# A change to a kernel

A Trainium2 kernel in Tile for eight cores. Each change is traced through the code before it is run; then its result is given, and at the end why.

## The reference

~~~python
import jax, jax.numpy as jnp
from jax import lax
import numpy as np
D_MODEL = 1024
BATCH = 1
SEQ = 2048
DEPTH = 1
CHUNK = 64
HEAD_DIM = 64
CONV_GROUPS = 8
CONV_DIM = CONV_GROUPS * HEAD_DIM
RWKV_HEADS = 8
RWKV_DIM = RWKV_HEADS * HEAD_DIM
MIX_DIM = CONV_DIM + RWKV_DIM
CONV_K = 3
DECAY_RANK = 64
ICLR_RANK = 64
GATE_RANK = 160
D_FF = 2816
RWKV_COLS = 3 * RWKV_DIM + DECAY_RANK + ICLR_RANK + GATE_RANK
IN_COLS = 3 * CONV_DIM + RWKV_COLS
RMS_EPS = 1e-6
GN_EPS = HEAD_DIM * 1e-5
kernel_name = 'hybrid_shortconv_rwkv7_convffn_block'
def _rms_norm(z, g):
    zf = z.astype(jnp.float32)
    zf = zf * lax.rsqrt(jnp.mean(zf * zf, axis=-1, keepdims=True) + RMS_EPS)
    return (zf * g.astype(jnp.float32)).astype(z.dtype)
def _causal_dwconv(z, w):
    c = z.shape[-1]
    return lax.conv_general_dilated(
        z, w[:, None, :].astype(z.dtype), window_strides=(1,),
        padding=[(CONV_K - 1, 0)], dimension_numbers=('NWC', 'WIO', 'NWC'),
        feature_group_count=c)
def _token_shift(z):
    return jnp.pad(z[:, :-1], ((0, 0), (1, 0), (0, 0)))
def _wkv7(r, decay, k, v, kk, a):
    b, t, h, n = r.shape
    n_chunks = t // CHUNK
    def to_chunks(z):
        return z.reshape(b, n_chunks, CHUNK, h, n).transpose(1, 2, 0, 3, 4)
    def step(S, inp):
        r_t, w_t, k_t, v_t, kk_t, a_t = inp
        sa = jnp.einsum('bhvk,bhk->bhv', S, -kk_t)
        S = (S * w_t[:, :, None, :] + sa[..., None] * (kk_t * a_t)[:, :, None, :]
             + v_t[..., None] * k_t[:, :, None, :])
        return S, jnp.einsum('bhvk,bhk->bhv', S, r_t)
    def chunk_step(S, inp):
        return lax.scan(step, S, inp)
    S0 = jnp.zeros((b, h, n, n), jnp.float32)
    xs = tuple(to_chunks(z) for z in (r, decay, k, v, kk, a))
    _, y = lax.scan(chunk_step, S0, xs)
    return y.transpose(2, 0, 1, 3, 4).reshape(b, t, h, n)
def _head_group_norm(y, wgt, bias):
    mu = jnp.mean(y, axis=-1, keepdims=True)
    var = jnp.mean(jnp.square(y - mu), axis=-1, keepdims=True)
    yn = (y - mu) * lax.rsqrt(var + GN_EPS)
    b, t, h, n = y.shape
    return yn.reshape(b, t, h * n) * wgt.astype(jnp.float32) + bias.astype(jnp.float32)
def _token_mixer(xn, w_in, conv_a_w, shift_mu, w0, w2, a0, a2, g2, k_k, k_a, r_k,
                 lnx_w, lnx_b, w_out):
    b, t, _ = xn.shape
    p = jnp.einsum('btd,de->bte', xn, w_in)
    gB, gC, hA = jnp.split(p[..., :3 * CONV_DIM], 3, axis=-1)
    y_a = gC * _causal_dwconv(gB * hA, conv_a_w)
    q = p[..., 3 * CONV_DIM:]
    q = q + (_token_shift(q) - q) * shift_mu
    splits = np.cumsum([RWKV_DIM, RWKV_DIM, RWKV_DIM, DECAY_RANK, ICLR_RANK]).tolist()
    r, k, v, wd, ad, gd = jnp.split(q, splits, axis=-1)
    wdf = wd.astype(jnp.float32)
    w_log = -jax.nn.softplus(-(w0.astype(jnp.float32)
                               + jnp.tanh(wdf) @ w2.astype(jnp.float32))) - 0.5
    decay = jnp.exp(-jnp.exp(w_log))
    a = jax.nn.sigmoid(a0 + ad @ a2)
    g = jax.nn.sigmoid(gd) @ g2
    heads = lambda z: z.astype(jnp.float32).reshape(b, t, RWKV_HEADS, HEAD_DIM)
    pheads = lambda z: z.astype(jnp.float32).reshape(RWKV_HEADS, HEAD_DIM)
    r4, k4, v4, a4, d4 = heads(r), heads(k), heads(v), heads(a), heads(decay)
    kk = k4 * pheads(k_k)
    kk = kk / jnp.maximum(jnp.linalg.norm(kk, axis=-1, keepdims=True), 1e-12)
    k4 = k4 * (1.0 + (a4 - 1.0) * pheads(k_a))
    y = _wkv7(r4, d4, k4, v4, kk, a4)
    y_b = _head_group_norm(y, lnx_w, lnx_b)
    bonus = jnp.sum(r4 * k4 * r_k.astype(jnp.float32), axis=-1, keepdims=True) * v4
    y_b = (y_b + bonus.reshape(b, t, RWKV_DIM)).astype(xn.dtype) * g
    return jnp.einsum('bte,ed->btd', jnp.concatenate([y_a, y_b], axis=-1), w_out)
def _channel_mixer(hn, w_up, ffn_conv_w, ffn_conv_b, w_down):
    f = jnp.einsum('btd,df->btf', hn, w_up)
    f = _causal_dwconv(f, ffn_conv_w) + ffn_conv_b
    gate, up = jnp.split(f, 2, axis=-1)
    return jnp.einsum('btf,fd->btd', jax.nn.gelu(gate) * up, w_down)
def setup_float32(seed: int = 0) -> dict:
    key = jax.random.key(0)
    ks = iter(jax.random.split(key, 32))
    nrm = lambda shape, s: jax.random.normal(next(ks), shape, jnp.float32) * s
    L = DEPTH
    return {
        'x': jax.random.normal(next(ks), (BATCH, SEQ, D_MODEL), jnp.float32),
        'pre_mix_g': 1.0 + nrm((L, D_MODEL), 0.02),
        'w_in': nrm((L, D_MODEL, IN_COLS), D_MODEL ** -0.5),
        'conv_a_w': nrm((L, CONV_K, CONV_DIM), 0.5),
        'shift_mu': jax.random.uniform(next(ks), (L, RWKV_COLS), jnp.float32),
        'w0': jax.random.uniform(next(ks), (L, RWKV_DIM), jnp.float32, -6.0, 0.0),
        'w2': nrm((L, DECAY_RANK, RWKV_DIM), 0.1),
        'a0': nrm((L, RWKV_DIM), 0.1),
        'a2': nrm((L, ICLR_RANK, RWKV_DIM), ICLR_RANK ** -0.5),
        'g2': nrm((L, GATE_RANK, RWKV_DIM), GATE_RANK ** -0.5),
        'k_k': 0.85 + nrm((L, RWKV_DIM), 0.02),
        'k_a': 1.0 + nrm((L, RWKV_DIM), 0.02),
        'r_k': nrm((L, RWKV_HEADS, HEAD_DIM), 0.1),
        'lnx_w': 1.0 + nrm((L, RWKV_DIM), 0.02),
        'lnx_b': nrm((L, RWKV_DIM), 0.01),
        'w_out': nrm((L, MIX_DIM, D_MODEL), MIX_DIM ** -0.5),
        'post_mix_g': 1.0 + nrm((L, D_MODEL), 0.02),
        'pre_ffn_g': 1.0 + nrm((L, D_MODEL), 0.02),
        'w_up': nrm((L, D_MODEL, 2 * D_FF), D_MODEL ** -0.5),
        'ffn_conv_w': nrm((L, CONV_K, 2 * D_FF), 0.5),
        'ffn_conv_b': nrm((L, 2 * D_FF), 0.01),
        'w_down': nrm((L, D_FF, D_MODEL), D_FF ** -0.5),
        'post_ffn_g': 1.0 + nrm((L, D_MODEL), 0.02),
    }
def reference_float32(x, pre_mix_g, w_in, conv_a_w, shift_mu, w0, w2, a0, a2, g2, k_k, k_a, r_k,
              lnx_w, lnx_b, w_out, post_mix_g, pre_ffn_g, w_up, ffn_conv_w, ffn_conv_b,
              w_down, post_ffn_g):
    h = x
    for l in range(DEPTH):
        mix = _token_mixer(_rms_norm(h, pre_mix_g[l]), w_in[l], conv_a_w[l], shift_mu[l],
                           w0[l], w2[l], a0[l], a2[l], g2[l], k_k[l], k_a[l], r_k[l],
                           lnx_w[l], lnx_b[l], w_out[l])
        h = h + _rms_norm(mix, post_mix_g[l])
        ffn = _channel_mixer(_rms_norm(h, pre_ffn_g[l]), w_up[l], ffn_conv_w[l],
                             ffn_conv_b[l], w_down[l])
        h = h + _rms_norm(ffn, post_ffn_g[l])
    return h
_drawn_inputs = setup_float32
def setup_float32(seed=0):
    import zlib
    import numpy as np
    out = dict(_drawn_inputs(seed))
    spreads = {}
    factors = {'w2': 3.252,
     'a0': 3.448,
     'k_k': 15.791,
     'k_a': 5.65,
     'lnx_w': 6.178,
     'lnx_b': 29.639,
     'post_mix_g': 3.467,
     'pre_ffn_g': 3.44,
     'ffn_conv_b': 5.976,
     'post_ffn_g': 17.191}
    for name, (base, spread) in spreads.items():
        noise = np.random.default_rng([zlib.crc32(name.encode()), seed]).standard_normal(out[name].shape)
        drawn = base * np.exp(spread * noise) if base else spread * noise
        out[name] = __import__('jax').numpy.asarray(drawn.astype(out[name].dtype))
    for name, factor in factors.items():
        out[name] = (out[name] * factor).astype(out[name].dtype)
    return out
def setup_inputs():
    return {k: jnp.asarray(v).astype(jnp.bfloat16) for k, v in setup_float32(0).items()}
def reference(**inputs):
    out = reference_float32(**{k: v.astype(jnp.float32) for k, v in inputs.items()})
    return jax.tree.map(lambda v: v.astype(jnp.bfloat16), out)
~~~

## The kernel

This version passes the check below. Parts that the changes do not touch are left out, as marked.

~~~python
import numpy as np
import ml_dtypes
import concourse.bass as bass
from concourse import mybir
from concourse.replica_groups import get_cc_xor_peer_info
BF = mybir.dt.bfloat16
F32 = mybir.dt.float32
ACT = mybir.ActivationFunctionType
ALU = mybir.AluOpType
NCORE = 8
TOK = 256
NIN = 260
NM = 258
LN2 = 0.6931471805599453
def input_shard_spec():
    return {}
C_ID, C_IST, C_CST, C_BON, C_MA, C_MR, C_MP, C_SC, C_ONE, C_END = (
    0, 128, 192, 256, 384, 448, 512, 576, 832, 960)
def _consts():
    c = np.zeros((128, C_END), np.float32)
    c[:, C_ID:C_ID + 128] = np.eye(128)
    i64 = np.eye(64)
# ... lines 23 to 34 left out
def _pidtab():
    tb = np.zeros((8, 128, 17), np.float32)
    for p in range(8):
        tb[p, :, 0] = float(p > 0)
        tb[p, :, 1 + p] = 1.0
        if p > 0:
            tb[p, :, 9 + p - 1] = 1.0
    return tb.reshape(8 * 128, 17)
def kernel(tc, ins, outs):
    nc = tc.nc
    out = outs[0]
    V, S, G, P = nc.vector, nc.scalar, nc.gpsimd, nc.tensor
    cst_d = nc.inline_tensor(_consts(), name="cst_tab")
    pid_d = nc.inline_tensor(_pidtab(), name="pid_tab")
    def mm(o, l, r, start=True, stop=True):
        mm.last = P.matmul(o, l, r, start=start, stop=stop, skip_group_check=True)
        return mm.last
    def bc(ap, n):
        return ap.unsqueeze(2).to_broadcast(list(ap.shape) + [n])
# ... lines 54 to 59 left out
    A = mid.enter_context(tc.sbuf_pool(name="A", bufs=1))
# ... lines 61 to 65 left out
    x_tm = [A0.tile([128, 1024], BF, name=f"x_tm{i}") for i in range(2)]
    x_h = A0.tile([4, 1024], BF, name="x_h")
    pm = pers.tile([128, 17], F32, name="pm")
    cst = pers.tile([128, C_END], BF, name="cst")
    par1 = pers.tile([128, 128], BF, name="par1")
    par = pers.tile([128, 128], BF, name="par")
    V.memset(par1[:], 0.0)
    V.memset(par[:], 0.0)
    first = S.preload_act_table_set("natural_log_exp_and_others")
# ... lines 75 to 85 left out
    w2p = pers.tile([128, 512], BF, name="w2p")
    a2p = pers.tile([128, 512], BF, name="a2p")
    g2a = pers.tile([128, 512], BF, name="g2a")
    g2b = pers.tile([32, 512], BF, name="g2b")
    V.memset(w2p[64:128, :], 0.0)
    V.memset(a2p[0:64, :], 0.0)
    def prow(eng, t, base, row, name, src, n):
        eng.dma_start(out=t[row:row + n, :], in_=src.rearrange("(n p) -> n p", p=128))
        off[name] = base + row
# ... lines 95 to 104 left out
    def wload(src, shape, pool=wpool, tag="w", bufs=8):
        t = pool.tile([128, 4096], BF, name="wslot", tag=tag, bufs=bufs)
        n = shape[0] * shape[1]
        v = t[:, 0:n].rearrange("p (a b) -> p a b", b=shape[1])
        nc.sync.dma_start(out=v, in_=src)
        return v
    w_in = ins["w_in"][0].rearrange("(k p) c -> p k c", p=128)
    WL = wload(w_in[:, :, 3072:3360], (8, 288))
# ... lines 113 to 120 left out
    def late(src):
        t = wpool.tile([128, 4096], BF, name="wslot", tag="w", bufs=8)
        v = t[:].rearrange("p (a b) -> p a b", b=512)
        wgate.append((v, src))
        return v
# ... lines 126 to 129 left out
    WO = [late(w_o[:, :, i * 512:(i + 1) * 512]) for i in range(2)]
# ... lines 131 to 135 left out
    pf = pers.tile([128, 80], F32, name="pf")
    pd = pers.tile([128, 64], F32, name="pd")
    fc = pers.tile([128, 176], F32, name="fc")
    xT = pers.tile([128, 8, NM], BF, name="xT")
    yT = pers.tile([128, 8, NM], BF, name="yT")
    every = pers.tile([128, 8, 528], BF, name="every")
    mine = pers.tile([128, 528], BF, name="mine")
    ohI = pers.tile([128, 16, 64], BF, name="ohI")
    def PF(name, i):
        return pf[:, off[name] + i:off[name] + i + 1]
    def pm_tile(name="mmp"):
        return psA.tile([128, 512], F32, name=name, tag="ps", bufs=8)
    def pw_tile(name="wkp"):
        return psA.tile([128, 512], F32, name=name, tag="ps", bufs=8)
    xnT = A.tile([128, 8, NIN], BF, name="xnT")
    rkb = A.tile([128, 4, 128], BF, name="rkb")
    sqs = A0.tile([128, 1024], BF, name="sqs")
    xn = [A0.tile([128, 1024], BF, name=f"xn{i}") for i in range(2)]
    xm = A0.tile([4, 1024], BF, name="xm")
    eps_r = pers.tile([128, 1], F32, name="eps_r")
    V.memset(eps_r[:], 1e-6)
    def AF(*args, **kw):
        with tc.issue_after(first.ins):
            return S.activation(*args, **kw)
    pt = psA.tile([128, 32], BF, name="pt", tag="ps", bufs=8)
# ... lines 161 to 164 left out
    tph = psA.tile([128, 8, 4], BF, name="tph", tag="ps", bufs=8)
    for k in range(8):
        P.transpose(tph[:, k, :], xm[:, k * 128:(k + 1) * 128], ident[0:4, 0:4])
    xhT = A0.tile([128, 8, 4], F32, name="xhT")
    V.tensor_copy(xhT[:], tph[:])
    xhq = A0.tile([128, 8, 4], BF, name="xhq")
# ... lines 171 to 174 left out
    rh = A0.tile([128, 8], F32, name="rh")
    with tc.manual_schedule(engines={mybir.EngineType.Activation}):
        for i in range(2):
            s1 = A0.tile([128, 4], F32, name=f"s1_{i}")
# ... lines 179 to 189 left out
    def xT_part(i):
        for hf in range(2):
            tp = psA.tile([128, 4, 128], BF, name="tp", tag="ps", bufs=8)
            for k in range(4):
                kk_ = hf * 4 + k
                P.transpose(tp[:, k, :], x_tm[i][:, kk_ * 128:(kk_ + 1) * 128], ident)
            V.tensor_copy(xT[:, hf * 4:hf * 4 + 4, 2 + i * 128:130 + i * 128], tp[:])
    def xnT_part(i):
        for hf in range(2):
            tp = psA.tile([128, 4, 128], BF, name="tp", tag="ps", bufs=8)
            for k in range(4):
                kk_ = hf * 4 + k
                P.transpose(tp[:, k, :], xn[i][:, kk_ * 128:(kk_ + 1) * 128], ident)
            V.tensor_tensor(xnT[:, hf * 4:hf * 4 + 4, 4 + i * 128:132 + i * 128], tp[:],
                            bc(pf[:, hf * 4:hf * 4 + 4], 128), ALU.mult)
# ... lines 205 to 211 left out
    def proj(w, c0, n):
        ps = pm_tile()
        for k in range(8):
            last = mm(ps[0:n, 0:NIN], w[:, k, c0:c0 + n], xnT[:, k, :], k == 0, k == 7)
        proj.last = last
        return ps
    def shifted(w, c0, n, mi, dst, dve=False, pool=False):
        ps = proj(w, c0, n)
        t = A1.tile([128, NM], BF, name="sh", tag="sh", bufs=4)
# ... lines 221 to 224 left out
        if pool:
            u_ = A1.tile([128, NM], BF, name="shp", tag="shp", bufs=2)
# ... lines 227 to 231 left out
    def gate_act(fn, o, i_, **kw):
        with tc.issue_after(tload.ins):
            tanhs.append(S.activation(o, i_, fn, **kw))
    manual = contextlib.ExitStack()
    manual.enter_context(tc.manual_schedule(engines={mybir.EngineType.PE}))
    lo = A1.tile([128, NM], BF, name="lo")
    shifted(WL, 0, 128, 12, lo[:])
    gate_mm = proj.last
    gdq = [A1.tile([128, NM], BF, name="gdq0"), A1.tile([32, NM], BF, name="gdq1")]
# ... lines 241 to 244 left out
    sz = A1.tile([128, 4, TOK], F32, name="sz")
    sa = A1.tile([128, 4, NM], BF, name="sa")
    g = A.tile([128, 4, NM], BF, name="g")
# ... lines 248 to 256 left out
    with contextlib.ExitStack() as st_:
        for t_ in tanhs:
            st_.enter_context(tc.issue_after(t_.ins))
        lnexp = S.preload_act_table_set("natural_log_exp_and_others")
    def AE(*args, **kw):
        with tc.issue_after(lnexp.ins):
            return S.activation(*args, **kw)
    kkb = A.tile([128, 4, 128], BF, name="kkb")
    def params2():
        pt = psA.tile([128, 48], BF, name="pt", tag="ps", bufs=8)
        P.transpose(pt[:], par[0:48, :], ident[0:48, 0:48])
        V.tensor_copy(pf[:, 32:80], pt[:])
        V.tensor_tensor(pd[:, 32:36], pf[:, off["kk"]:off["kk"] + 4], pf[:, off["kk"]:off["kk"] + 4], ALU.mult)
        V.tensor_scalar(pd[:, 28:32], pf[:, off["ka"]:off["ka"] + 4], -1.0, 1.0, ALU.mult, ALU.add)
        for i in range(4):
            (G if i else V).tensor_scalar(kkb[:, i, :], bones, pd[:, 32 + i:33 + i], None, ALU.mult)
    def params3():
        for i in range(4):
            behind(G.tensor_scalar(rkb[:, i, :], bones, PF("rk", i), None, ALU.mult), late_mm[0])
    r = A.tile([128, 4, NM], BF, name="r")
    k = A1.tile([128, 4, NM], BF, name="k")
    v = A.tile([128, 4, NM], BF, name="v")
    bbg = A.tile([128, 4, NM], BF, name="bbg")
    gE = A.tile([128, 4, 4], F32, name="gE")
    Yl = A.tile([128, 4, NM], BF, name="Yl")
    Rt = A.tile([128, 4, NM], BF, name="Rt")
    bias_rn = A.tile([128, 1], F32, name="brn")
    V.memset(bias_rn[:], 16 * LN2)
    HP = [dict() for _ in range(4)]
    j4 = lambda ap: ap.rearrange("p (j t) -> p j t", t=64)
    HB = [slice(0, 64), slice(64, 128)]
    def mb(c0, n):
        return cst[:, c0:c0 + n].unsqueeze(1).to_broadcast([128, 4, n])
    def t1(name, dt=BF, n=TOK, bufs=2):
        return A1.tile([128, n], dt, name=name, tag=name, bufs=bufs)
    DEC = 0.60653065971263342
    def proj_k(i):
        shifted(Wk, i * 128, 128, 4 + i, k[:, i, :], i < 2)
    def scan(i):
        c = sz[:, i, :]
        V.tensor_tensor_scan(c, cst[:, C_SC:C_SC + 256], sz[:, i, :], 0.0, ALU.mult, ALU.add)
        c3 = j4(c)
        E1 = A1.tile([128, 4, 65], BF, name=f"E1_{i}")
        G.memset(E1[:, :, 0:1], 1.0)
        E3 = t1("E3", bufs=4)
        AE(E3[:], c, ACT.Exp, scale=DEC)
        AE(E1[:, :, 1:65], c3, ACT.Exp, scale=-DEC)
        AE(gE[:, i, :], c3[:, :, 63], ACT.Exp, scale=-DEC)
        dI = A1.tile([128, TOK], BF, name=f"dI{i}")
        gEb = bc(gE[:, i, :], 64)
# ... lines 307 to 309 left out
    def ksquare(i):
        ksq = t1("ksq")
        V.tensor_tensor(ksq[:], k[:, i, 2:NM], k[:, i, 2:NM], ALU.mult)
        HP[i]["ksq"] = ksq
    def norm_k(i):
        d = HP[i]
        ps = pw_tile()
        mm(ps[:, 0:TOK], kkb[:, i, :], d["ksq"][:])
        ln = t1("ln", F32)
        V.tensor_scalar(ln[:], ps[:, 0:TOK], 1e-24, None, ALU.max)
        AE(ln[:], ln[:], ACT.Ln, scale=float(2.0 ** 32))
        rn = t1("rn")
        AE(rn[:], ln[:], ACT.Exp, scale=-0.5, bias=bias_rn[:])
        d["rn"] = rn
    def prep_k(i):
        d = HP[i]
        E1, E3, gEb, rn = d["E1"], d["E3"], d["gEb"], d["rn"]
        kn = t1("kn")
        V.scalar_tensor_tensor(kn[:], k[:, i, 2:NM], PF("kk", i), rn[:], ALU.mult, ALU.mult)
        AR = A.tile([128, 4, 2, 64], BF, name=f"AR{i}")
        Bf, Kf, Bg, Kg = t1("Bf", bufs=4), t1("Kf", bufs=4), t1("Bg", bufs=4), t1("Kg", bufs=4)
        V.tensor_tensor(AR[:, :, 0, :], j4(kn[:]), E1[:, :, 0:64], ALU.mult)
        V.tensor_tensor(Bf[:], kn[:], d["saE"][:], ALU.mult)
        V.tensor_tensor(AR[:, :, 1, :], j4(r[:, i, 2:NM]), E1[:, :, 1:65], ALU.mult)
        G.tensor_tensor(j4(Bg[:]), j4(Bf[:]), gEb, ALU.mult)
        d.update(AR=AR, Bf=Bf, Kf=Kf, Bg=Bg, Kg=Kg)
    def prep_m(i):
# ... lines 337 to 340 left out
        if i < 1:
            S.activation(k4[:], sa[:, i, :], ACT.Identity, scale=PF("ka", i), bias=pd[:, 28 + i:29 + i])
        else:
            V.tensor_scalar(k4[:], sa[:, i, :], PF("ka", i), pd[:, 28 + i:29 + i], ALU.mult, ALU.add)
        G.tensor_tensor(k4[:], k4[:], k[:, i, :], ALU.mult)
        G.tensor_tensor(Kf[:], k4[:, 2:NM], E3[:], ALU.mult)
        G.tensor_tensor(j4(Kg[:]), j4(Kf[:]), gEb, ALU.mult)
        d["k4"] = k4
    def prep_r(i):
        d = HP[i]
        shifted(Wr, i * 128, 128, i, r[:, i, :])
    def prep_v(i):
        shifted(Wv, i * 128, 128, 8 + i, v[:, i, :], pool=True)
    def scores_a(i):
        d = HP[i]
        AR, Bf = d["AR"], d["Bf"]
        QTB = A.tile([128, 4, 2, 64], BF, name=f"QTB{i}")
        QP = A1.tile([128, 4, 3, 64], BF, name=f"QP{i}", bufs=2)
# ... lines 359 to 368 left out
        V.tensor_tensor(QP[:, :, 2, :], s3, mb(C_MP, 64), ALU.mult)
        V.tensor_tensor(QP[:, :, 1, :], QTB[:, :, 0, :], mb(C_IST, 64), ALU.add)
        d.update(QTB=QTB, QP=QP)
    def scores_b(i):
        d = HP[i]
        AR, Kf = d["AR"], d["Kf"]
        MM_ = A.tile([128, 4, 2, 64], BF, name=f"MM{i}")
# ... lines 376 to 384 left out
    def tokmaj(i):
        d = HP[i]
        AR, Bg, Kg, k4 = d["AR"], d["Bg"], d["Kg"], d["k4"]
        VB = A.tile([128, 2, 4, 64], BF, name=f"VB{i}")
        RX = A.tile([128, 3, 4, 64], BF, name=f"RX{i}")
# ... lines 390 to 405 left out
    def bonus_a(i):
        rk = t1("rkk", n=NM)
        behind(G.tensor_tensor(rk[:], r[:, i, :], HP[i]["k4"][:], ALU.mult), late_mm[0])
        HP[i]["rkk"] = rk
    def bonus_b(i):
        ps = pw_tile()
        mm(ps[:, 0:NM], rkb[:, i, :], HP[i]["rkk"][:])
        V.tensor_tensor(bbg[:, i, :], ps[:, 0:NM], v[:, i, :], ALU.mult)
        V.tensor_scalar(bbg[:, i, :], bbg[:, i, :], PF("lb", i), None, ALU.add)
    def mv(i):
        d = HP[i]
        pv = pw_tile()
        pv3 = pv[:, 0:256].rearrange("p (j c) -> p j c", c=64)
        for j in range(4):
            for b in HB:
                mm(pv3[b, j], d["MM"][b, j, 0, :], d["VB"][b, 0, j, :])
        (V.tensor_copy if i % 2 else S.copy)(d["RX"][:, 0], pv3)
    def level(i, lev):
        d = HP[i]
        QP = d["QP"]
        va, sa_ = (V.tensor_copy, S.copy) if i % 2 else (S.copy, V.tensor_copy)
        if i < 2 and lev < 2:
            va = sa_ = S.copy
        if lev == 0:
            QTB = d["QTB"]
# ... lines 431 to 439 left out
        QPn = A1.tile([128, 4, 3, 64], BF, name=f"QP{i}", bufs=2)
        d["QP"] = QPn
        if lev == 5:
            l1 = pw_tile()
            l13 = l1[:, 0:256].rearrange("p (j c) -> p j c", c=64)
            for j in range(4):
                for b in HB:
                    mm(l13[b, j, :], QP[b, j, 2, :], QP[b, j, 1, :], True, False)
                for b in HB:
                    mm(l13[b, j, :], ist[b, :], QP[b, j, 1, :], False, True)
            va(QPn[:, :, 1, :], l13)
            return
        bk = [pw_tile()[:, 0:384].rearrange("p (j q c) -> p j q c", j=2, c=64) for _ in range(2)]
        q0 = 0 if lev < 4 else 1
        for jj in range(2):
            for h in range(2):
                for e in range(2):
                    o, j = HB[e ^ h], 2 * h + jj
                    mm(bk[h][o, jj, q0:2, :], QP[HB[e], j, 2, :], QP[HB[e], j, q0:2, :], True, False)
            for h in range(2):
                for e in range(2):
                    mm(bk[h][HB[e ^ h], jj, 1, :], ist[HB[e], :], QP[HB[e], 2 * h + jj, 1, :], False, True)
        for jj in range(2):
            for h in range(2):
# ... lines 464 to 468 left out
    def fin_x(i):
        d = HP[i]
        QT, RX = d["QP"], d["RX"]
        xp = pw_tile()
        xp4 = xp[:].rearrange("p (j q c) -> p j q c", j=4, c=64)
        XW = A.tile([128, 4, 2, 64], BF, name=f"XW{i}")
        for j in range(4):
            for b in HB:
                mm(xp4[b, j], QT[b, j, 1, :], RX[b, 0:2, j, :])
        S.copy(XW[:].rearrange("p j q c -> p (j q c)"), xp[:])
        d["XW"] = XW
    def fin_g(i):
        d = HP[i]
        XW, VB, AR, QTB = d["XW"], d["VB"], d["AR"], d["QTB"]
        gp = pw_tile()
        gp3 = gp[:].rearrange("p (q j c) -> p q j c", q=2, c=64)
        GT = A.tile([128, 4, 64], BF, name=f"GT{i}")
        Re = A.tile([128, 4, 64], BF, name=f"Re{i}")
# ... lines 487 to 493 left out
    fcr = [pers.tile([88, 128], BF, name=f"fcr{i}") for i in range(2)]
    fcw = ins["ffn_conv_w"][0].rearrange("k (n p) -> (k n) p", p=128)
    nc.sync.dma_start(out=fcr[0][:], in_=fcw[0:88, :])
    nc.sync.dma_start(out=fcr[1][0:44, :], in_=fcw[88:132, :])
    nc.sync.dma_start(out=fcr[1][44:88, :], in_=ins["ffn_conv_b"][0].rearrange("(n p) -> n p", p=128))
    gpb = pers.tile([128, 1024], BF, name="gpb")
    nc.sync.dma_start(out=gpb[:], in_=ins["post_ffn_g"][0:1, :].to_broadcast([128, 1024]))
    for v_, src in wgate:
        dma = nc.sync.dma_start(out=v_, in_=src)
        tc.add_manual_dep(dma.ins, gate_mm.ins.name, mybir.DependencyInfo(
            mybir.DependencyClass.Sync, mybir.DependencyReason.DATA), reason="conv weights behind the first projection")
    def behind(op, other):
        tc.add_manual_dep(op.ins, other.ins.name, mybir.DependencyInfo(
            mybir.DependencyClass.Sync, mybir.DependencyReason.DATA), reason="keep the queue free for what comes first")
    def gate(i):
        ps = pw_tile()
        mm(ps[:, 0:NM], g2a[:, i * 128:(i + 1) * 128], sgd[0][:], True, False)
        mm(ps[:, 0:NM], g2b[:, i * 128:(i + 1) * 128], sgd[1][:], False, True)
        S.copy(g[:, i, :], ps[:, 0:NM])
    late_mm = []
    def mark():
        late_mm.append(mm(pw_tile()[:, 0:64], ident, ist))
    ORDER = """proj_k0 params2 ksquare0 proj_k1 norm_k0 ksquare1 scan0 proj_k2 ksquare2 prep_r0 norm_k1 prep_k0 scan1 prep_v0
# ... lines 517 to 524 left out
    def run(names):
        for n_ in names:
            if n_ in stages:
                stages[n_]()
            elif n_[:-2] in stages:
                stages[n_[:-2]](int(n_[-2]), int(n_[-1]))
            else:
                stages[n_[:-1]](int(n_[-1]))
    part = A.tile([128, 8, NM], BF, name="part")
    cv = {}
    def conv_b(i):
        ps = proj(WgB, i * 128, 128)
        gB = A.tile([128, NIN], BF, name="gB", tag="gB", bufs=2)
        S.copy(gB[:], ps[:, 0:NIN])
        cv["gB"] = gB
    def conv_h(i):
        ps = proj(WhA, i * 128, 128)
        u = A.tile([128, NIN], BF, name="u", tag="u", bufs=2)
        V.tensor_tensor(u[:], ps[:, 0:NIN], cv["gB"][:], ALU.mult)
        t0 = A.tile([128, NM], BF, name="t0", tag="t0", bufs=1)
        t1_ = A.tile([128, NM], BF, name="t1", tag="t1", bufs=1)
        t2 = A.tile([128, NM], BF, name="t2", tag="t2", bufs=1)
        V.tensor_scalar(t0[:], u[:, 0:NM], PF("ca", i), None, ALU.mult)
        V.tensor_scalar(t1_[:], u[:, 1:1 + NM], PF("ca", 4 + i), None, ALU.mult)
        V.tensor_scalar(t2[:], u[:, 2:2 + NM], PF("ca", 8 + i), None, ALU.mult)
        V.tensor_tensor(t1_[:], t1_[:], t2[:], ALU.add)
        V.tensor_tensor(t0[:], t0[:], t1_[:], ALU.add)
        cv["t0"] = t0
    def conv_c(i):
        ps = proj(WgC, i * 128, 128)
        V.tensor_tensor(yT[:, i, :], ps[:, 2:2 + NM], cv["t0"][:], ALU.mult)
    def half_out(dt):
        ps = pm_tile()
        for e in range(4):
            mm(ps[:, 0:NM], WO[dt // 4][:, e, (dt % 4) * 128:(dt % 4 + 1) * 128], yT[:, e, :], e == 0, e == 3)
        (V.tensor_copy if dt % 2 else S.copy)(part[:, dt, :], ps[:, 0:NM])
    fillers = []
    for i in range(4):
        fillers += [(conv_b, i), (conv_h, i), (conv_c, i)]
    fillers += [(half_out, dt) for dt in range(8)]
    def fill(n):
        for _ in range(min(n, len(fillers))):
            f, i = fillers.pop(0)
            f(i)
    run(ORDER)
    V.tensor_tensor(ohI[:], bc(pm[:, 1:17], 64), ist.unsqueeze(1).to_broadcast([128, 16, 64]), ALU.mult)
    zer = A.tile([128, 512], BF, name="zer")
# ... lines 572 to 575 left out
    for j in range(4):
        if j < 3:
            Sst[j] = [A.tile([128, 2, 128], BF, name=f"Sst{q}", bufs=3) for q in range(2)]
        prv = Sst.get(j - 1)
        for q in range(2):
            sp = pw_tile()
            sp3 = sp[:, 0:256].rearrange("p (i n) -> p i n", i=2)
            for e in range(2):
                i = 2 * q + e
                d = HP[i]
                for b in HB:
                    mm(sp3[b, e, 0:64], d["VB"][b, 1, j, :], d["XW"][b, j, 0, :], True, False)
                    mm(sp3[b, e, 0:64], d["RX"][b, 2, j, :], d["VB"][b, 0, j, :], False, j == 0)
                    if j > 0:
                        mm(sp3[b, e, 0:64], d["GT"][b, j, :], prv[q][b, e, 0:64], False, True)
                    if j == 0:
                        mm(sp3[b, e, 64:128], d["GT"][b, j, :], ist[b, :])
                    elif j < 3:
                        mm(sp3[b, e, 64:128], d["GT"][b, j, :], prv[q][b, e, 64:128])
                    else:
                        mm(sp3[b, e, 64:128], prv[q][b, e, 64:128], d["GT"][b, j, :])
            cp = V.tensor_copy if q == 0 else S.copy
            if j < 3:
                cp(Sst[j][q][:], sp3)
            else:
                cp(mv_[:, 0, 2 * q:2 * q + 2], sp3[:, :, 64:128])
                cp(mv_[:, 1, 2 * q:2 * q + 2], sp3[:, :, 0:64])
        if j < 3:
            fill(1 if j else 0)
            run((("bonus_a2", "bonus_a3"), ("bonus_b2",), ("bonus_b3",))[j])
            fill(1)
    def outputs(op3, j, c0):
        for i in range(4):
            d = HP[i]
            for b in HB:
                mm(op3[b, 0, i], d["XW"][b, j, 0, :], d["QTB"][b, j, 1, c0:], True, False)
                mm(op3[b, 0, i], d["VB"][b, 0, j, :], d["MM"][b, j, 1, c0:], False, j == 0)
                if j > 0:
                    mm(op3[b, 0, i], Sst[j - 1][i // 2][b, i % 2, 0:64], d["Re"][b, j, c0:], False, True)
                    mm(op3[b, 1, i], Sst[j - 1][i // 2][b, i % 2, 64:128], d["Re"][b, j, c0:])
    op = pw_tile()
# ... lines 617 to 619 left out
    V.tensor_copy(mh[:, 0], op3[:, 1])
    with tc.collective(replica_groups=[list(range(8))], shared_outs=[every[:]], sems=1) as cc:
        (recv,) = cc.sems
        inc = cc.remote_dma_broadcast_einops(every[:], mine[:], remote_sem=recv, repeat="R p f -> S p R f")
        cc.wait_inc(recv, inc, acquire=[every[:]])
    for j in range(4):
# ... lines 626 to 629 left out
        if j == 0:
            for i in range(4):
                G.tensor_copy(Rt[:, i, 2:66], HP[i]["Re"][:, 0, :])
        else:
            S.copy(Rt[:, :, 2 + j * 64:66 + j * 64], op3[:, 1])
    for i in range(4):
        behind(G.tensor_tensor(bbg[:, i, :], bbg[:, i, :], g[:, i, :], ALU.mult), mm.last)
        behind(G.tensor_scalar(g[:, i, :], g[:, i, :], PF("lw", i), None, ALU.mult), mm.last)
    fill(len(fillers) - 9)
    for i in range(2):
        pt2 = psA.tile([128, 128], BF, name="pt2", tag="ps", bufs=8)
        P.transpose(pt2[:, 0:88], fcr[i][:], ident[0:88, 0:88])
        V.tensor_copy(fc[:, i * 88:(i + 1) * 88], pt2[:, 0:88])
    e1.close()
    e2 = contextlib.ExitStack()
    A2 = e2.enter_context(tc.sbuf_pool(name="A2", bufs=1, reuse_waits="tile"))
    eps_gn = A2.tile([128, 1], F32, name="eps_gn")
    V.memset(eps_gn[:], 64e-5)
    hal = A2.tile([128, 16], F32, name="hal")
    hb = A2.tile([128, 16], BF, name="hb")
    hm = A2.tile([128, 8, 16], F32, name="hm")
    ev = every[:, :, 0:512].rearrange("p r (q i c) -> p r q i c", q=2, c=64)
    sel = pw_tile("sel")
    mm(sel[:], zer[:, 0:128], zer[:], True, False)
    Sc = [ev[:, 0, 1, 2 * q:2 * q + 2] for q in range(2)]
    def select(n, Sc):
        for q in range(2):
            for b in HB:
                mm(sel[b, 128 * q:128 * q + 128], ohI[b, 1 + n, :], Sc[q][b], False, False)
                if n < 6:
                    mm(sel[b, 256 + 128 * q:384 + 128 * q], ohI[b, 9 + n, :], Sc[q][b], False, False)
    for n in range(1, 7):
        Sx = [A2.tile([128, 2, 64], BF, name=f"Sx{q}", bufs=3) for q in range(2)]
        for q in range(2):
            ps = pw_tile()
            p3 = ps[:, 0:128].rearrange("p (i c) -> p i c", c=64)
            for b in HB:
                mm(ps[b, 0:128], ist[b, :], ev[b, n, 1, 2 * q:2 * q + 2], True, False)
            for e in range(2):
                for b in HB:
                    mm(p3[b, e], ev[b, n, 0, 2 * q + e, :], Sc[q][b, e, :], False, True)
            (V.tensor_copy if q == 0 else S.copy)(Sx[q][:], p3)
        select(n - 1, Sc)
        fill(1)
        Sc = [t[:] for t in Sx]
    V.tensor_tensor(hm[:], every[:, :, 512:528], bc(pm[:, 9:17], 16), ALU.mult)
    V.tensor_reduce(hal[:], hm[:].rearrange("p r c -> p c r"), mybir.AxisListType.X, ALU.add)
    V.tensor_copy(hb[:], hal[:])
    V.tensor_copy(Yl[:, :, 0:2], hb[:, 8:16].rearrange("p (i c) -> p i c", c=2))
    select(6, Sc)
    SS = A2.tile([128, 2, 4, 64], BF, name="SS")
# ... lines 681 to 683 left out
    sqx = A2.tile([128, 8, NM], BF, name="sqx")
    for dt in range(8):
        behind(G.tensor_tensor(sqx[:, dt, :], xT[:, dt, :], xT[:, dt, :], ALU.mult), mm.last)
    prefx = A2.tile([128, 8, NM], BF, name="prefx")
    for dt in range(8):
        behind(V.tensor_scalar(prefx[:, dt, :], xT[:, dt, :], PF("pref", dt), None, ALU.mult), mm.last)
    yps, ycs, ysqs = [], [], []
    for i in range(4):
        ps = pw_tile()
        mm(ps[:, 0:NM], ident, Yl[:, i, :], True, False)
        for b in HB:
            mm(ps[b, 2:NM], SS[b, 0, i, :], Rt[b, i, 2:NM], False, True)
            mm(ps[b, 0:2], SS[b, 1, i, :], hb[b, 2 * i:2 * i + 2], False, True)
        ysq = A2.tile([128, NM], BF, name="ysq", tag="ysq", bufs=4)
        S.activation(ysq[:], ps[:, 0:NM], ACT.Square)
        yc = A2.tile([128, NM], BF, name="yc", tag="yc", bufs=4)
        V.tensor_tensor(yc[:], ps[:, 0:NM], g[:, i, :], ALU.mult)
# ... lines 701 to 703 left out
    for i in range(4):
# ... lines 705 to 707 left out
        lnv = A2.tile([128, NM], F32, name="lnv", tag="lnv", bufs=4)
        AE(lnv[:], ps2[:, 0:NM], ACT.Ln, scale=1.0 / 64, bias=eps_gn[:])
        rs = A2.tile([128, NM], BF, name="rs", tag="rs", bufs=4)
        AE(rs[:], lnv[:], ACT.Exp, scale=-0.5)
        V.tensor_tensor(yc[:], yc[:], rs[:], ALU.mult)
        V.tensor_tensor(yT[:, 4 + i, :], yc[:], bbg[:, i, :], ALU.add)
    m_ = wpool.tile([128, 4096], BF, name="m_", tag="w")[:, 0:8 * NM].rearrange("p (k c) -> p k c", c=NM)
    w_up = ins["w_up"][0].rearrange("(k p) c -> p k c", p=128)
    WUg = {}
    WUu = {}
    def upload(q, d, o):
        n = 512 if q < 5 else 256
        d[q] = wload(w_up[:, :, o + q * 512:o + q * 512 + n], (8, n))
    for q in range(2):
        upload(q, WUg, 0)
        upload(q, WUu, 2816)
    mp = A2.tile([128, 8, NM], BF, name="mp")
# ... lines 725 to 731 left out
    def outp(dt, es_):
        if dt not in owp:
            owp[dt] = pm_tile()
            mm(owp[dt][:, 0:NM], ident, part[:, dt, :], True, False)
        for e in es_:
            mm(owp[dt][:, 0:NM], WO[dt // 4][:, 4 + e, (dt % 4) * 128:(dt % 4 + 1) * 128], yT[:, 4 + e, :], False, e == 3)
    sq_t = {}
    def evac(dt):
        ps = owp.pop(dt)
        sq1 = A2.tile([128, NM], BF, name="sq1", bufs=3)
        sq2 = A2.tile([128, NM], BF, name="sq2", bufs=3)
        xm_ = A2.tile([128, NM], BF, name="xmm", bufs=3)
        S.activation(sq1[:], ps[:, 0:NM], ACT.Square)
        V.tensor_scalar(m_[:, dt, :], ps[:, 0:NM], PF("post", dt), None, ALU.mult)
        S.activation(sq2[:], m_[:, dt, :], ACT.Square)
        V.tensor_tensor(xm_[:], m_[:, dt, :], xT[:, dt, :], ALU.mult)
        V.tensor_scalar(mp[:, dt, :], m_[:, dt, :], PF("pref", dt), None, ALU.mult)
        sq_t[dt] = (sq1, sq2, xm_)
    def sumup(dt):
        for e in range(3):
            mm(sums[e][:, 0:NM], ones, sq_t[dt][e][:], dt == 0, dt == 7)
# ... lines 753 to 755 left out
    for dt in range(8):
        outp(dt, [3] if dt < 4 else range(4))
        evac(dt)
        if dt > 1:
            sumup(dt - 2)
    sumup(6)
    mm(sums[0][:, 0:NM], ones, sq_t[7][0][:], False, True)
    ps0 = pm_tile()
    for dt in range(8):
        mm(ps0[:, 0:NM], ones, sqx[:, dt, :], dt == 0, dt == 7)
    S0 = A2.tile([128, NM], F32, name="S0")
    for e in (1, 2):
        mm(sums[e][:, 0:NM], ones, sq_t[7][e][:], False, True)
    def rstd(src, name, rr):
        lnm = A2.tile([128, NM], F32, name="lnm" + name)
        AE(lnm[:], src, ACT.Ln, scale=1.0 / 1024, bias=eps_r[:])
        return AE(rr, lnm[:], ACT.Exp, scale=-0.5)
    def upmm_(ps, w, c0, src, k):
        mm(ps[:, 0:NM], w[:, k, c0:c0 + 128], src, k == 0, k == 7)
    rstd(sums[0][:, 0:NM], "a", r1)
    S.copy(S0[:], ps0[:, 0:NM])
    first4 = [pm_tile() for _ in range(4)]
    w_ = A2.tile([128, NM], F32, name="ssw")
    hps = {}
    def hpre(dt, E_):
        t = A2.tile([128, NM], BF, name="t", tag="t", bufs=8)
        E_.tensor_tensor(t[:], mp[:, dt, :], r1, ALU.mult)
        hp_ = A2.tile([128, NM], BF, name="hp", tag="hp", bufs=8)
        E_.tensor_tensor(hp_[:], t[:], prefx[:, dt, :], ALU.add)
        hps[dt] = hp_
    hpre(6, G)
    hpre(7, G)
    for dt in range(8):
# ... lines 789 to 792 left out
        if dt == 4:
            V.scalar_tensor_tensor(w_[:], sums[2][:, 0:NM], 2.0, w_[:], ALU.mult, ALU.add)
        for e in range(4):
            upmm_(first4[e], (WUg, WUu)[e % 2][0], (e // 2) * 128, hps[dt][:], dt)
    V.tensor_tensor(w_[:], w_[:], r1, ALU.mult)
    V.tensor_tensor(w_[:], w_[:], S0[:], ALU.add)
    V.tensor_scalar(w_[:], w_[:], 0.0, None, ALU.max)
    last = rstd(w_[:], "b", r2)
    with tc.issue_after(last.ins):
        S.preload_act_table(ACT.Gelu_apprx_tanh)
    V.tensor_scalar(r2[:, 0:2], r2[:, 0:2], pm[:, 0:1], None, ALU.mult)
    for dt in (6, 7):
        G.tensor_tensor(hn[:, dt, :], hps[dt][:], r2, ALU.mult)
# ... lines 806 to 813 left out
    B = es.enter_context(tc.sbuf_pool(name="B", bufs=1, reuse_waits="tile"))
    htm = B.tile([128, 1024], BF, name="htm")
    hun = [B.tile([128, 512], BF, name=f"hun{u}") for u in range(3)]
    UN = [(64, 0), (32, 64), (32, 96)]
    un = {}
    gact = B.tile([128, 22, TOK], BF, name="gact")
    def conv(ps, fi):
        t0 = B.tile([128, TOK], F32, name="c0", tag="c0", bufs=4)
        S.activation(t0[:], ps[:, 2:NM], ACT.Identity, scale=fc[:, 88 + fi:89 + fi], bias=fc[:, 132 + fi:133 + fi])
        t1 = B.tile([128, TOK], F32, name="c1", tag="c1", bufs=4)
        V.scalar_tensor_tensor(t1[:], ps[:, 1:257], fc[:, 44 + fi:45 + fi], t0[:], ALU.mult, ALU.add)
        t2 = B.tile([128, TOK], BF, name="c2", tag="c2", bufs=6)
        V.scalar_tensor_tensor(t2[:], ps[:, 0:256], fc[:, fi:fi + 1], t1[:], ALU.mult, ALU.add)
        return t2
    DN = {}
# ... lines 829 to 831 left out
    for q in range(6):
        n = 4 if q < 5 else 2
        DN[q] = wload(w_dn[:, q * 4:q * 4 + n, :], (n, 1024), B, f"dn{q}", 1)
    def upmm(w, c0):
        ps = psB.tile([128, 512], F32, name="up", tag="up", bufs=8)
        for kq in range(8):
            mm(ps[:, 0:NM], w[:, kq, c0:c0 + 128], hn[:, kq, :], kq == 0, kq == 7)
        return ps
    for fi in range(22):
        q, c0 = fi // 4, (fi % 4) * 128
        pg = upmm(WUg[q], c0) if fi > 1 else us[2 * fi]
        tg = conv(pg, fi)
        pu = upmm(WUu[q], c0) if fi > 1 else us[2 * fi + 1]
        tu = conv(pu, 22 + fi)
        gl = B.tile([128, TOK], BF, name="gl", tag="gl", bufs=3)
        S.activation(gl[:], tg[:], ACT.Gelu_apprx_tanh)
        G.tensor_tensor(gact[:, fi, :], gl[:], tu[:], ALU.mult)
        if fi < 8:
            t = B.tile([128, NM], BF, name="hr", tag="hr", bufs=2)
            G.tensor_tensor(t[:], m_[:, fi, :], r1, ALU.mult)
            G.tensor_tensor(h[:, fi, :], t[:], xT[:, fi, :], ALU.add)
        if fi == 7:
            upload(3, WUu, 2816)
            for q in (4, 5):
                upload(q, WUg, 0)
                upload(q, WUu, 2816)
        if fi == 13:
            tp = psB.tile([128, 8, 128], BF, name="tpb", tag="up", bufs=8)
            for kq in range(8):
                P.transpose(tp[:, kq, :], h[:, kq, 2:130], ident)
            S.copy(htm[:].rearrange("p (k c) -> p k c", c=128), tp[:])
        if fi == 15:
            for u in range(3):
                n, t0 = UN[u]
                nk = n // 16
                tp = psB.tile([128, 4, 128], BF, name="tpb", tag="up", bufs=8)
                for kq in range(8):
                    P.transpose(tp[kq // nk * n:kq // nk * n + n, kq % nk, :], h[:, kq, 130 + t0:130 + t0 + n], ident)
                S.copy(hun[u][:, 0:8 * n], tp[:, 0:nk].rearrange("p k c -> p (k c)"))
    pair = {e: B.tile([128, 128], F32, name=f"pair{e}") for e in (2, 4)}
    for e in range(2):
        G.tensor_copy(pair[2][:, e * 64:e * 64 + 64], ist)
    V.tensor_tensor(pair[4][:, 0:32], pair[2][:, 0:32], pair[2][:, 32:64], ALU.add)
    for e in range(1, 4):
        G.tensor_copy(pair[4][:, e * 32:e * 32 + 32], pair[4][:, 0:32])
    negb = B.tile([128, 1], F32, name="negb")
    G.memset(negb[:], -0.5)
    fe = [wpool.tile([128, 4096], BF, name="fe", tag="w")[:].rearrange("p (r c) -> p r c", r=8) for _ in range(5)]
    for f_ in fe:
        G.memset(f_[:, 1:8, :], 0.0)
    oo = [B.tile([128, 512], BF, name=f"oo{q}") for q in range(5)]
    outv = out[0].rearrange("(r q p) c -> q p r c", q=2, p=128)
    hs = [slice(0, 512), slice(512, 1024)]
    with tc.collective(replica_groups=[list(range(8))], shared_outs=fe, sems=5) as cc:
        def exchange(first, sends, own, stores):
            for arm in tc.SwitchCoreId([mybir.EngineType.Pool, mybir.EngineType.SP], n=128):
                r_ = arm.logical % 8
                base = arm.logical - r_
                if r_:
                    to = get_cc_xor_peer_info(arm.logical, r_)
                    for sem, dst, src in sends:
                        cc.remote_dma(fe[dst[0]][dst[1], r_, 0:dst[2]], src, remote_sem=cc.sems[sem], pid=to.peer_pid,
                                      routing_id=to.peer_routing_id, dma_engine_mask=to.peer_dma_mask)
                else:
                    total = sum(bin(get_cc_xor_peer_info(base + e, e).peer_dma_mask).count("1") for e in range(1, 8))
                    if first:
                        cc.wait_entry_barrier(synchronizes=fe)
                    for sem, q in {s_[0]: s_[1][0] for s_ in sends}.items():
                        cc.wait_inc(cc.sems[sem], total, acquire=[fe[q]])
                    for dst, src in own:
                        nc.sync.dma_start(out=dst, in_=src)
                    for dst, src in stores:
                        nc.sync.dma_start(out=dst, in_=src)
        full = slice(0, 128)
        pd_ = [psB.tile([128, 512], F32, name="dn", tag="up", bufs=8) for _ in range(2)]
        for lo_, hi_ in ((0, 20), (20, 22)):
            for hf in range(2):
                for kq in range(lo_, hi_):
                    mm(pd_[hf][:], gact[:, kq, 0:128], DN[kq // 4][:, kq % 4, hs[hf]], kq == 0, kq == 21)
        junk = B.tile([128, 1024], BF, name="junk")
        sx = B.tile([128, 6], F32, name="sx", tag="sx", bufs=3)
        yg = B.tile([128, 1024], BF, name="yg", tag="yg", bufs=1)
        for hf in range(2):
            S.activation(junk[:, hs[hf]], pd_[hf][:], ACT.Square, scale=1.0 / 32, accum_out=sx[:, hf:hf + 1])
            V.tensor_tensor(yg[:, hs[hf]], pd_[hf][:], gpb[:, hs[hf]], ALU.mult)
        V.scalar_tensor_tensor(sx[:, 2:3], sx[:, 0:1], 1e-6, sx[:, 1:2], ALU.add, ALU.add)
        G.tensor_tensor(sx[:, 4:5], sx[:, 2:3], negb[:], ALU.pow)
        V.scalar_tensor_tensor(oo[0][:], yg[:, hs[0]], sx[:, 4:5], htm[:, hs[0]], ALU.mult, ALU.add)
        t = B.tile([128, 512], BF, name="ot")
        S.activation(t[:], yg[:, hs[1]], ACT.Copy, scale=sx[:, 4:5])
        V.tensor_tensor(oo[1][:], t[:], htm[:, hs[1]], ALU.add)
        exchange(True, [(q, (q, full, 512), oo[q][:]) for q in range(2)],
                 [(outv[0][:, 0, hs[q]], oo[q][:]) for q in range(2)],
                 [(outv[0][:, 1:8, hs[q]], fe[q][:, 1:8, :]) for q in range(2)])
        def unit(u, ks):
            n, t0 = UN[u]
            if u not in un:
                un[u] = [psB.tile([128, 512], F32, name="dn", tag="up", bufs=8) for _ in range(128 // n)]
            for kq in ks:
                for e in range(128 // n):
                    mm(un[u][e][e * n:e * n + n, 0:8 * n], gact[:, kq, 128 + t0:128 + t0 + n],
                       DN[kq // 4][:, kq % 4, e * 8 * n:(e + 1) * 8 * n], kq == 0, kq == 21)
        unit(0, range(22))
        for u in range(3):
            n, t0 = UN[u]
            ng, nc_ = 128 // n, 8 * n
            sx = B.tile([128, 6], F32, name="sx", tag="sx", bufs=3)
            yu = B.tile([128, 512], BF, name="yu", tag="yu", bufs=2)
            P_ = [slice(e * n, e * n + n) for e in range(ng)]
            src = [un[u][e][P_[e], 0:nc_] for e in range(ng)]
            for e in range(ng):
                if e < 3:
                    S.activation(junk[P_[e], 0:nc_], src[e], ACT.Square, scale=1.0 / 32, accum_out=sx[P_[e], 0:1])
                else:
                    V.tensor_copy(junk[P_[e], 512:512 + nc_], src[e])
                    V.tensor_tensor_reduce(junk[P_[e], 0:nc_], src[e], junk[P_[e], 512:512 + nc_], 1.0 / 1024, 0.0,
                                           ALU.mult, ALU.add, accum_out=sx[P_[e], 0:1])
            for e in (1, 0) if ng == 2 else (3, 2, 1, 0):
                V.tensor_tensor(yu[P_[e], 0:nc_], src[e], gpb[P_[e], e * nc_:(e + 1) * nc_], ALU.mult)
            if u < 2:
                unit(u + 1, range(12))
            pc = 0 if u == 0 else 256
            pss = un[u][0][:, pc:pc + 1]
            mm(pss, pair[ng][:], sx[:, 0:1])
            if u < 2:
                unit(u + 1, range(12, 22))
            V.tensor_scalar(sx[:, 2:3], pss, 1e-6, None, ALU.add)
            G.tensor_tensor(sx[:, 4:5], sx[:, 2:3], negb[:], ALU.pow)
            ou = oo[2 + u]
            V.tensor_scalar(yu[:, 0:nc_], yu[:, 0:nc_], sx[:, 4:5], None, ALU.mult)
            V.tensor_tensor(ou[:, 0:nc_], yu[:, 0:nc_], hun[u][:, 0:nc_], ALU.add)
            ov = out[0].rearrange("(r t) (e c) -> e t r c", r=8, e=ng)[:, 128 + t0:128 + t0 + n]
            exchange(False, [(2 + u, (2 + u, full, nc_), ou[:, 0:nc_])],
                     [(ov[e, :, 0, :], ou[P_[e], 0:nc_]) for e in range(ng)],
                     [(ov[e, :, 1:8, :], fe[2 + u][P_[e], 1:8, 0:nc_]) for e in range(ng)])
    manual.close()
    es.close()
~~~

## The check

Each version is built for the chip and then run in the instruction-level simulator with its race detector on. The run must end, and the outputs must be finite and agree with the reference within bounds. A version can fail by a data race, a semaphore race, a deadlock, NaN or inf, wrong values, a read of memory that it has not written, or a refusal by the build. The simulator fills memory that was never written with NaN and refuses most reads of bytes that still belong to an earlier tile. Tile gives a tile its slot at its first write; tiles of one tag take their slots in the order in which the code first writes them, while other ready work may be reordered; a deadlock over slots is found when the kernel is built.

## Change 1, to the kernel above

~~~diff
--- before.py
+++ after.py
@@ -879,12 +879,13 @@
     fe = [wpool.tile([128, 4096], BF, name="fe", tag="w")[:].rearrange("p (r c) -> p r c", r=8) for _ in range(5)]
     for f_ in fe:
         G.memset(f_[:, 1:8, :], 0.0)
-    oo = [B.tile([128, 512], BF, name=f"oo{q}") for q in range(5)]
+    oo = [B.tile([128, 512], BF, name=f"oo{q}") for q in range(2)]
     outv = out[0].rearrange("(r q p) c -> q p r c", q=2, p=128)
     hs = [slice(0, 512), slice(512, 1024)]
     with tc.collective(replica_groups=[list(range(8))], shared_outs=fe, sems=5) as cc:
-        def exchange(first, sends, own, stores):
-            for arm in tc.SwitchCoreId([mybir.EngineType.Pool, mybir.EngineType.SP], n=128):
+        def exchange(first, sends, own, stores, last=False):
+            two = [mybir.EngineType.Activation] if last else []
+            for arm in tc.SwitchCoreId([mybir.EngineType.Pool, mybir.EngineType.SP] + two, n=128):
                 r_ = arm.logical % 8
                 base = arm.logical - r_
                 if r_:
@@ -900,8 +901,8 @@
                         cc.wait_inc(cc.sems[sem], total, acquire=[fe[q]])
                     for dst, src in own:
                         nc.sync.dma_start(out=dst, in_=src)
-                    for dst, src in stores:
-                        nc.sync.dma_start(out=dst, in_=src)
+                    for n_, (dst, src) in enumerate(stores):
+                        (nc.scalar if last and n_ % 2 else nc.sync).dma_start(out=dst, in_=src)
         full = slice(0, 128)
         pd_ = [psB.tile([128, 512], F32, name="dn", tag="up", bufs=8) for _ in range(2)]
         for lo_, hi_ in ((0, 20), (20, 22)):
@@ -939,15 +940,18 @@
             yu = B.tile([128, 512], BF, name="yu", tag="yu", bufs=2)
             P_ = [slice(e * n, e * n + n) for e in range(ng)]
             src = [un[u][e][P_[e], 0:nc_] for e in range(ng)]
-            for e in range(ng):
-                if e < 3:
-                    S.activation(junk[P_[e], 0:nc_], src[e], ACT.Square, scale=1.0 / 32, accum_out=sx[P_[e], 0:1])
-                else:
-                    V.tensor_copy(junk[P_[e], 512:512 + nc_], src[e])
-                    V.tensor_tensor_reduce(junk[P_[e], 0:nc_], src[e], junk[P_[e], 512:512 + nc_], 1.0 / 1024, 0.0,
-                                           ALU.mult, ALU.add, accum_out=sx[P_[e], 0:1])
-            for e in (1, 0) if ng == 2 else (3, 2, 1, 0):
-                V.tensor_tensor(yu[P_[e], 0:nc_], src[e], gpb[P_[e], e * nc_:(e + 1) * nc_], ALU.mult)
+            for e in range(3 if ng == 4 else 2):
+                S.activation(junk[P_[e], 0:nc_], src[e], ACT.Square, scale=1.0 / 32, accum_out=sx[P_[e], 0:1])
+            def ymul(e, s_):
+                V.tensor_tensor(yu[P_[e], 0:nc_], s_, gpb[P_[e], e * nc_:(e + 1) * nc_], ALU.mult)
+            if ng == 4:
+                raw = junk[P_[3], 512:512 + nc_]
+                V.tensor_copy(raw, src[3])
+                sq3 = V.tensor_tensor_reduce(junk[P_[3], 0:nc_], src[3], raw, 1.0 / 1024, 0.0,
+                                             ALU.mult, ALU.add, accum_out=sx[P_[3], 0:1])
+                with tc.issue_after(sq3.ins):
+                    ymul(3, raw)
+                    ymul(0, src[0])
             if u < 2:
                 unit(u + 1, range(12))
             pc = 0 if u == 0 else 256
@@ -955,14 +959,16 @@
             mm(pss, pair[ng][:], sx[:, 0:1])
             if u < 2:
                 unit(u + 1, range(12, 22))
-            V.tensor_scalar(sx[:, 2:3], pss, 1e-6, None, ALU.add)
+            ssum = V.tensor_scalar(sx[:, 2:3], pss, 1e-6, None, ALU.add)
+            for e in (1, 0) if ng == 2 else (1, 2):
+                with tc.issue_after(ssum.ins) if ng == 4 else contextlib.nullcontext():
+                    ymul(e, src[e])
             G.tensor_tensor(sx[:, 4:5], sx[:, 2:3], negb[:], ALU.pow)
-            ou = oo[2 + u]
+            ou = fe[2 + u][:, 0, :]
             V.tensor_scalar(yu[:, 0:nc_], yu[:, 0:nc_], sx[:, 4:5], None, ALU.mult)
             V.tensor_tensor(ou[:, 0:nc_], yu[:, 0:nc_], hun[u][:, 0:nc_], ALU.add)
             ov = out[0].rearrange("(r t) (e c) -> e t r c", r=8, e=ng)[:, 128 + t0:128 + t0 + n]
             exchange(False, [(2 + u, (2 + u, full, nc_), ou[:, 0:nc_])],
-                     [(ov[e, :, 0, :], ou[P_[e], 0:nc_]) for e in range(ng)],
-                     [(ov[e, :, 1:8, :], fe[2 + u][P_[e], 1:8, 0:nc_]) for e in range(ng)])
+                     [], [(ov[e], fe[2 + u][P_[e], :, 0:nc_]) for e in range(ng)], u == 2)
     manual.close()
     es.close()
~~~

### Trace

1. The hunks, in order:
   - `oo` shrinks from five tiles to two.
   - `exchange` gains `last`, which adds Activation to `SwitchCoreId`.
   - With `last`, the odd entries of `stores` are issued from `nc.scalar`.
   - In the unit loop, the squares stay on ScalarE for e = 0..2 (ng 4) or e = 0, 1 (ng 2). `ymul` replaces the inline multiply. For ng 4, rows e = 3 and e = 0 are multiplied early, with e = 3 read from `raw` in `junk`.
   - The remaining multiplies, (1, 0) for ng 2 and (1, 2) for ng 4, move below the `pss` matmul and `ssum`.
   - `ou` becomes `fe[2 + u][:, 0, :]`. The own stores are dropped and the remaining stores take all eight rows.

2. `oo` with two tiles: who still uses `oo[2..4]`? The first exchange uses `oo[q]` for q in range(2), written as `oo[0]` and `oo[1]`. The only other use was `ou = oo[2 + u]`, which is replaced. No name is left dangling, and the space shrinks by 3 × 1 KiB per partition.

3. Row 0 of `fe[2 + u]`: is it written before it is read? The memset covers `f_[:, 1:8, :]` only. `V.tensor_tensor(ou[:, 0:nc_], ...)` writes row 0 on all 128 partitions and columns 0:nc_. The stores read `fe[2 + u][P_[e], :, 0:nc_]`, so exactly those columns. At u=0 that is 512 columns, and at u=1 and u=2 it is 256. Nothing unwritten is read.

4. Do peers write row 0 remotely? The send goes to `fe[dst[0]][dst[1], r_, 0:dst[2]]` only in `if r_:`, so to rows 1..7. Core r_ = 0 writes row 0 locally, and the byte ranges are disjoint. On the other seven cores row 0 is only the send source. How the builder treats a local write to a tile named in `shared_outs` between the barrier and the acquire is not visible in the printed lines.

5. Shapes of the merged stores. `ov` is rearranged to e t r c and cut to n tokens, so `ov[e]` is [n, 8, nc_]. The source is [n, 8, nc_] as well: [64, 8, 512] at u=0 and [32, 8, 256] later. The partitions come from dim 0. Row 0 now carries the own part, so `[]` for `own` loses nothing.

6. Activation in the last switch. At u=2 there are four stores: n_ = 0 and 2 go on SP, 1 and 3 on ACT. Could the ACT ones read before the arrivals? `cc.wait_inc(..., acquire=[fe[q]])` names the tile that they read, so the dependency tracker has an edge from it to either queue. The Trainium skill states that DMAs issued from SP and ACT are both hardware-generated and share the sixteen engines. The two queues write different `ov[e]` ranges, so their mutual order is irrelevant.

7. The early multiplies for ng 4. `raw = junk[P_[3], 512:768]` is written by `V.tensor_copy` and then read by the reduce and by `ymul(3, raw)`. Both SBUF inputs of that multiply start at partition 96, as does `gpb[P_[3], ...]`, so the quadrants agree. `raw` is BF, so row 3 takes one extra rounding, which is small. Every name in `ymul` is bound at call time within the same iteration.

8. The moved multiplies: does anything change the PSUM source between its old read and its new one? The line in between is `mm(pss, pair[ng][:], sx[:, 0:1])`, with `pss = un[u][0][:, pc:pc + 1]` and `pc = 0 if u == 0 else 256`.
   - u=1 and u=2 (ng 4): nc_ = 256, so the data occupy columns 0:256 and `pss` is column 256. `src[0]` is multiplied early anyway, and `src[1]` and `src[2]` lie in other tiles. No overlap.
   - u=0 (ng 2): n = 64, nc_ = 512. `src[0] = un[0][0][0:64, 0:512]` fills its whole 2 KiB bank on those partitions. `pss` is `un[0][0][0:128, 0:1]`, so it includes column 0 of `src[0]`.

9. Following u=0. Before the change, `ymul` for e = 0 preceded the matmul in the code, so the matmul waited for that read. Now the code order is: squares into `sx[:, 0:1]`, `mm(pss, ...)`, `ssum`, then `ymul(1, src[1])` and `ymul(0, src[0])`. The matmul starts its own group (start=True), which overwrites column 0 on all 128 output partitions. By the Trainium skill, a first_mm matmul overwrites the elements that it addresses and leaves other bytes alone, so columns 1..511 survive.

10. Is there a schedule on which `ymul(0)` still reads the old column? The read is recorded after the matmul's write of the same bytes, so it is a tracked read-after-write. It always follows, and no race arises. Every schedule yields the overwritten column.

11. The size of the error. `pair[2]` stacks two identities, so `pss[p]` is the token's sum of squares over 1024 columns divided by 1024: the mean square. Then `yu[0:64, 0]` = meansquare × gpb[0], and multiplying by the inverse rms gives rms × g0 in place of y0 / rms × g0. The FFN rms is not near zero: `pre_ffn_g` is scaled by 3.44 and the convolved gate and up values are a few units each, so an rms of several is expected. With `post_ffn_g` near 17, output column 0 becomes about a hundred instead of a value spread by about 17. This hits 64 tokens on each of the eight cores, 512 elements, all finite.

12. PSUM slots. The tag `up` has 8: two `pd_`, two for unit 0, four for unit 1. Unit 2's four are first written during u=1, after `pd_` and `un[0]` have their last reads in u=0's code. The later `ymul` at u=0 needs only the `pss` matmul, which PE issues before unit 2. No cycle follows.

13. Weighing. The ACT stores and the local row of `fe` show no fault in the printed lines, apart from the unseen builder rule of step 4. The certain fault is at u=0: `ymul(0, src[0])` reads a bank whose column 0 the `pss` matmul has replaced. The access is ordered, initialised and finite, so the forecast is a run that ends with wrong values in output column 0 for tokens 128..191 of each core's 256.

Verdict before the run: it gives wrong values (chance of passing: 4 in 100).

### Result

The version gave wrong values.

~~~text
AssertionError: relative error 9.784491e-02 > 2e-2
assert 0.09784491188273879 < 0.02
~~~

## Trying a fix

Steps 8 to 11 found it: `ymul(0, src[0])` at u=0 reads column 0 after the `pss` matmul replaced it, which gives the finite error 0.0978 against 2e-2. That read must precede the matmul; both unit 0 banks are full, so `pss` cannot simply move.

~~~diff
--- before.py
+++ after.py
@@ -953,4 +953,6 @@
                     ymul(3, raw)
                     ymul(0, src[0])
+            else:
+                ymul(0, src[0])
             if u < 2:
                 unit(u + 1, range(12))
@@ -961,5 +963,5 @@
                 unit(u + 1, range(12, 22))
             ssum = V.tensor_scalar(sx[:, 2:3], pss, 1e-6, None, ALU.add)
-            for e in (1, 0) if ng == 2 else (1, 2):
+            for e in (1,) if ng == 2 else (1, 2):
                 with tc.issue_after(ssum.ins) if ng == 4 else contextlib.nullcontext():
                     ymul(e, src[e])
~~~

With the multiply recorded first, the `pss` matmul must wait for that read, as it did before the change. `src[1]` lies in another tile, and for ng 4 `pss` is column 256, outside the data, so the later multiplies stay safe. Each row block is still multiplied once. No tile or slot is added. The remaining risk is a second numeric fault hidden by the first; the first run ended without a race or deadlock, so that risk is small. Chance of passing: 93 in 100.

The patched version passed the check.

The pass bears out the cause and restores the old order of one read and the matmul; it cures the fault and gives up only the late multiply of `src[0]` in unit 0. Row 0 of `fe`, the ACT stores and the early `raw` multiply were not tested alone. "must precede the matmul" holds only while `pss` stays in `un[0][0]`: a scratch tile of its own is another place to mend. "both unit 0 banks are full" holds only on the 64 partitions where each tile keeps its data; `pss` spans all 128, so no column of either tile is free for it. The patched version was not run on a chip.

## Why change 1 failed

The rule is that a matmul which starts a group overwrites the elements that it addresses, whatever the bank held; it comes from the Trainium skill's page "PSUM — Partial Sum Buffer". Before the change, the inline multiply stood above the `pss` matmul, so Tile made the matmul wait for that read. Tile keeps whichever order the code gives these two conflicting accesses, so the moved line reversed it without a race. A chip would compute the same wrong column.

The trace in hindsight. The forecast was right. Steps 8 and 9 decided it: the overlap of `pss` with `src[0]` at u=0, and the multiply placed after the matmul. Step 10 rightly excluded a race.

Step 12 says "Unit 2's four are first written during u=1, after `pd_` and `un[0]` have their last reads in u=0's code". Recounted: 2 + 2 + 4 fill the 8 slots, and unit 2 reuses four of them. The conclusion holds, but the clause is wrong for `pd_`: its last reads stand before the unit loop, in the loop that fills `yg`.

The pass settles, for the simulator, the doubt of step 4 about a local write to row 0 of `fe`, and the ACT stores of step 6, since the patched version keeps both.

To carry over. When a read of a PSUM tile is moved past a matmul that reuses a column of that tile as scratch, work out the scratch column and the data's width for each trip; here one unit's data filled the bank and the others left column 256 free.
